# A change to a kernel

A Trainium2 kernel in raw Bass. Each change is traced through the code before it is run; then its result is given, and at the end why.

## The inputs

From the reference program:

~~~python
D_MODEL = 1024
BATCH = 1
SEQ = 256
DEPTH = 1
GLA_HEADS = 4
GLA_DK = 64
GLA_DV = 128
GLA_GATE_RANK = 16
GLA_GATE_TEMP = 16.0
GLA_CHUNK = 64
SWA_HEADS = 8
SWA_KV_HEADS = 2
SWA_HEAD_DIM = 64
SWA_WINDOW = 128
SWA_BLOCK = 128
PEER_HEADS = 8
PEER_N_KEYS = 128
PEER_N_EXPERTS = PEER_N_KEYS * PEER_N_KEYS
PEER_QUERY_DIM = 256
PEER_TOPK = 16
PEER_TOKEN_BLOCK = 128
RMS_EPS = 1e-6
GLA_QK_WIDTH = GLA_HEADS * GLA_DK
GLA_WIDTH = GLA_HEADS * GLA_DV
SWA_WIDTH = SWA_HEADS * SWA_HEAD_DIM
SWA_KV_WIDTH = SWA_KV_HEADS * SWA_HEAD_DIM
MIX_WIDTH = GLA_WIDTH + SWA_WIDTH
IN_WIDTH = 2 * GLA_QK_WIDTH + GLA_WIDTH + GLA_GATE_RANK + GLA_WIDTH + SWA_WIDTH + 2 * SWA_KV_WIDTH
DEPTH_2 = 2
N_HEADS = 8
HEAD_DIM = D_MODEL // N_HEADS
Q_LORA = 256
KV_LORA = 128
IDX_HEADS = 8
IDX_DIM = 64
IDX_TOPK_MAX = 256
N_KV_GROUPS = 2
HEADS_PER_GROUP = N_HEADS // N_KV_GROUPS
CMP_LEN = 32
CMP_STRIDE = 16
CMP_HID = 256
SLC_BLK = 64
N_SLC_MAX = 16
WIN = 512
D_FF = 4 * D_MODEL
Q_BLK = 128
def setup_inputs(seed=0):
    out = dict(first_inputs(seed))
    for name, value in second_inputs(seed + 1).items():
        if name != "x":
            out[name + "_2"] = value
    return out
def setup_inputs(seed=0):
    import zlib
    import numpy as np
    out = dict(_drawn_inputs(seed))
    spreads = {}
    factors = {'norm2_g': 3.291,
     'b_gla_alpha': 2.944,
     'gla_norm_g': 3.818,
     'swa_norm_g': 3.269,
     'g_attn_2': 2.708,
     'g_mlp_2': 15.709,
     'a_g_q_lat_2': 3.11,
     'a_g_kv_lat_2': 8.0,
     'a_g_k_idx_2': 3.164,
     'g_kv_shared_2': 200.0,
     'cmp_pos_k_2': 28.37,
     'g_final_2': 175.449,
     'cmp_pos_v_2': 64.0}
    for name, (base, spread) in spreads.items():
        noise = np.random.default_rng([zlib.crc32(name.encode()), seed]).standard_normal(out[name].shape)
        drawn = base * np.exp(spread * noise) if base else spread * noise
        out[name] = __import__('jax').numpy.asarray(drawn.astype(out[name].dtype))
    for name, factor in factors.items():
        out[name] = (out[name] * factor).astype(out[name].dtype)
    return out
~~~

## The kernel

This version passes the check below. Parts that the changes do not touch are left out, as marked.

~~~python
from contextlib import ExitStack
import concourse.bass as bass
from concourse import mybir
ALU = mybir.AluOpType
ACT = mybir.ActivationFunctionType
F32 = mybir.dt.float32
BF16 = mybir.dt.bfloat16
F32R = mybir.dt.float32r
U32 = mybir.dt.uint32
I32 = mybir.dt.int32
AX = mybir.AxisListType.X
P = 128
T = 256
TT = T // P
D = 1024
# ... lines 16 to 19 left out
GH, GK, GV, CHUNK, SUB = 4, 64, 128, 64, 16
# ... lines 21 to 24 left out
SH, SD = 8, 64
PH, NKEY, TOPK = 8, 128, 16
NH, HD = 8, 128
IH, IDIM, ITOP = 8, 64, 64
QL = 256
NB = 32
CL, CS, NCMP = 32, 16, 15
HID = 256
FF = 4096
BROW = 384
_COUNTS = [("w_in", 18), ("w_out", 8), ("peer_q", 16), ("peer_u", 128),
           ("peer_v", 128), ("a_in", 4), ("uq", 2), ("q_idx", 1), ("uk", 1), ("uv", 1), ("a_o", 8), ("mlp0", 64),
           ("kv", 8), ("kv_t", 4), ("w1k", 8), ("w1v", 8), ("w2", 1), ("b_in", 8), ("b_o", 8), ("mlp1", 64)]
SLOT, _n = {}, 0
for _name, _k in _COUNTS:
    SLOT[_name] = _n
    _n += _k
# ... lines 42 to 47 stand in the diff
for _name, _k in _USES:
    USE[_name] = _n
    _n += _k
SPLIT, _n = {}, 0
for _name, _k in _COUNTS:
# ... lines 53 to 58 stand in the diff
_COLS = [("b_ada", 48), ("n1", 8), ("n2", 8), ("b_alpha", 2), ("gla_g", 4), ("swa_g", 4), ("fin", 8),
         ("attn", 16), ("mlp", 16), ("q_lat", 2), ("kv_lat", 1), ("k_idx", 1), ("kv_sh", 8), ("fin2", 8),
         ("pos_k", 32), ("pos_v", 32)]
COL, _n = {}, 0
for _name, _k in _COLS:
    COL[_name] = _n
# ... lines 65 to 75 left out
        for k in ("swa", "dsa", "nsa")}
OUTNO = []
for _u in UNITS:
    OUTNO.append((OUTNO[-1] if OUTNO else -1) + (1 if _u[4] else 0))
SEMS = """inputs_loaded consts_made casts_made c_silu ada_used chain_dve chain_act chain_pool slots_used evacs alr_psum
# ... lines 81 to 88 stand in the diff
cmp_t_copied out_ready out_stored""".split()
def build(nc, xT_d, c_d, cols_d, ada_d, weights_d, small_d, alpha_d, keys_d, relb_d, onehot_d, sinks_d, out_d):
    ctx = ExitStack()
    with ctx:
        place = {"next": -(-nc.sbuf_base // 64) * 64}
        def sb(name, shape, dt=F32, offset=None):
            size = {F32: 4, F32R: 4, BF16: 2}[dt]
            for k in shape[1:]:
                size *= k
            assert offset is not None or place["next"] + size <= nc.sbuf_usable_end
            if offset is None:
                offset = place["next"]
                place["next"] += -(-size // 64) * 64
            where[name] = offset
            return nc.alloc_sbuf_tensor_at(name, shape, dt, offset=offset)
        where = {}
# ... lines 105 to 109 left out
        ring_hi = sb("ring_hi", [P, 2, D], F32R)
        big = sb("big", [P, NKEY, T])
        XT = sb("XT", [P, C, T])
        Xh, Xl = sb("Xh", [P, C, T], F32R), sb("Xl", [P, C, T], F32R)
        scr = sb("scr", [P, 2 * D])
        sq = sb("sq", [P, C, T])
        R = sb("R", [P, 3 * T])
        tk = sb("tk", [P, 2304])
        ones = sb("ones", [P, P])
        ident = sb("ident", [P, P])
        iota = sb("iota", [P, P])
        zeros = sb("zeros", [P, T], BF16)
        cols = sb("cols", [P, NCOL])
# ... lines 123 to 129 stand in the diff
        at = {"front": 0, "back": 0}
        def area(part, *dims):
            n = 1
            for d in dims:
                n *= d
            v = bigf[:, at[part]:at[part] + n]
            at[part] += -(-n // 16) * 16
            assert at[part] <= NKEY * T
            if len(dims) == 2:
                v = v.rearrange("p (a b) -> p a b", b=dims[1])
            elif len(dims) == 3:
                v = v.rearrange("p (a b c) -> p a b c", b=dims[1], c=dims[2])
# ... lines 142 to 159 stand in the diff
        qg, kg = area("front", HP, T), area("front", HP, T)
        rs = area("front", GH, T)
        qs, ks = area("front", 4, T), area("front", T)
        vg, vs = area("front", TT, GH, P), area("front", TT, P)
        zb, zab, zln, la = (area("front", HP, T) for _ in range(4))
        B = area("front", HP, T)
# ... lines 166 to 193 left out
        KV = area("back", 12, T)
# ... lines 195 to 209 left out
        HTb = area("back", C, T)
        act_h, act_l = area_r("act_h", 4, T), area_r("act_l", 4, T)
        pacc = ctx.enter_context(nc.psum_tensor("pacc", [P, C, T], F32))
        paccf = pacc[:, :, :].rearrange("p a b -> p (a b)")
# ... lines 214 to 219 stand in the diff
        def column(name, i=0):
            return cols[:, COL[name] + i:COL[name] + i + 1]
        def strided(view, dims):
            a = view.ap
            return bass.AP(tensor=view.tensor, offset=view.offset, ap=[list(a[0])] + [list(d) for d in dims])
        def spread(keys):
            a = keys.ap
            return bass.AP(tensor=keys.tensor, offset=keys.offset, ap=[list(a[0]), [1, 4], [0, P]])
        def score_psum(u):
# ... lines 229 to 234 stand in the diff
            return paccf[rows, (1024, 0)[w % 2]:(1024, 0)[w % 2] + P]
        def keys_of(u):
            return P if UNITS[u][1] == 0 else T
        def tick(g, per_round, base):
            return base if g is None else g * per_round + base
        halves = (slice(0, 512), slice(512, D))
        def split_high(act, name, k, g=None):
            n = SLOT[name] + k
            act.wait_ge(slot_full[n % RING], tick(g, BODY // RING * 16, 16 * (n // RING + 1)))
            act.wait_ge(s["slots_used"], tick(g, BODY, n - 1))
            for half in halves:
                nc.scalar.activation(ring_hi[:, n % 2, half], ring[:, n % RING, half], ACT.Copy).then_inc(s["split_hi"], 1)
        def split_low(eng, api, name, k, g=None):
            n = SLOT[name] + k
# ... lines 249 to 255 stand in the diff
            for k in range(RING):
                sp.dma_start(ring[:, k, :], weights_d[k, :, :]).then_inc(slot_full[k], 16)
            with sp.Fori(1, NSLOT // RING) as g:
                for k in range(RING):
                    sp.wait_ge(s["slots_used"], g * RING + (k + 1 - RING))
                    sp.dma_start(ring[:, k, :], weights_d[bass.ds(g * RING + k, 1), :, :].rearrange("a p n -> (a p) n"))\
                        .then_inc(slot_full[k], 16)
            sp.wait_ge(s["out_ready"], 1)
            sp.dma_start(out_d, sq[:, :, :].rearrange("p a b -> p (a b)")).then_inc(s["out_stored"], 16)
            sp.wait_ge(s["out_stored"], 16)
        @block.gpsimd
        def _(pool):
            n = [0]
            def step(ins):
                n[0] += 1
                ins.then_inc(s["chain_pool"], 1)
                pool.wait_ge(s["chain_pool"], n[0])
# ... lines 273 to 288 left out
            nc.gpsimd.affine_select(out=ndist, in_=ndist, compare_op=ALU.is_ge, fill=NEG, base=-1,
                                    pattern=[[1, T]], channel_multiplier=-1).then_inc(s["consts_made"], 1)
            with pool.Fori(1, MOD // ARING) as g:
                for k in range(ARING):
# ... lines 293 to 320 stand in the diff
                src = bass.AP(tensor=row_dram.tensor, offset=h * P * BROW + P - 1, ap=[[BROW - 1, P], [1, T]])
                pool.dma_start(Bt[:, h, :], src).then_inc(s["bias_loaded"], 16)
            pool.dma_start(small, small_d[:, :, 16:48]).then_inc(s["bias_loaded"], 16)
            step(nc.gpsimd.memset(cmask, 1.0))
# ... lines 325 to 344 left out
        def _(pe):
            mm = nc.tensor.matmul
            def wait_slot(n):
                pe.wait_ge(slot_full[n % RING], 16 * (n // RING + 1))
            def project(n, e, rhs):
                wait_slot(n)
                if e >= 2:
                    pe.wait_ge(s["evacs"], e - 1)
# ... lines 353 to 355 left out
                last.then_inc(s["slots_used"], 1)
            def project_tokens(n, e, lhs):
                wait_slot(n)
                pe.wait_ge(s["evacs"], e - 1)
# ... lines 360 to 363 left out
                last.then_inc(s["slots_used"], 1)
            def norm_sum(k, chunks=C):
                pe.wait_ge(s["squares"], k)
                for c in range(chunks):
# ... lines 368 to 374 stand in the diff
                return mm(out, ring_lo[:, n % RING, w], xh, start=False, stop=stop, skip_group_check=True)
            def up_slot(name, k, e, g, per_round, x=None):
                n = SLOT[name] + k
                pe.wait_ge(s["evacs"], tick(g, per_round, e - 1))
                for c in range(C):
                    if c % 4 == 0:
                        split_ready(name, k, c // 4, g)
                        if x is not None:
                            pe.wait_ge(s["x_split"], 2 * XSPLIT[x] + c // 4 + 1)
                    last = three(entry(e), n, slice(c * P, (c + 1) * P), Xh[:, c, :], Xl[:, c, :], c == 0, c == C - 1)
                last.then_inc(s["slots_used"], 1)
            def down_slot(name, k, xh, xl, g):
                n = SLOT[name] + k
                for m in range(C):
                    if m % 4 == 0:
                        split_ready(name, k, m // 4, g)
                    last = three(pacc[:, m, :], n, slice(m * P, (m + 1) * P), xh, xl, False, False)
                last.then_inc(s["slots_used"], 1)
            def attend(kind, query, keys, values, extra=None):
# ... lines 394 to 408 left out
                def products(u):
# ... lines 410 to 497 left out
            mm(pn[:, :], ones[:, :], sq[:, 2:4, :], start=True, stop=True).then_inc(s["sums"], 1)
# ... lines 499 to 516 left out
            def key_scores(i):
                pe.wait_ge(s["evacs"], USE["peer_q"] + i + 1)
                if i >= 4:
                    pe.wait_ge(s["peer_copied"], i - 3)
                for tt in range(TT):
                    last = mm(paccf[:, i % 4 * 512 + tt * P:i % 4 * 512 + (tt + 1) * P], sq[:, i % 4, tt * P:(tt + 1) * P],
                              keysT[:, (i % 2) * P:(i % 2 + 1) * P], start=True, stop=True)
                last.then_inc(s["peer_scored"], 1)
            for i in range(2 * PH):
                up_slot("peer_q", i, USE["peer_q"] + i, None, 0, "peer" if i == 0 else None)
# ... lines 527 to 533 stand in the diff
            for tt in range(TT):
                for q in range(3):
# ... lines 536 to 555 stand in the diff
                              skip_group_check=True)
                return last
            def close_acc():
                for b in range(2 * 4):
# ... lines 560 to 571 stand in the diff
            pe.wait_ge(s["normed"], NORM["attn0"])
            for i in range(4):
                project(SLOT["a_in"] + i, USE["a_in"] + i, HTb)
            pe.wait_ge(s["bias_loaded"], 16 * (NH + 1))
            for tt in range(TT):
# ... lines 577 to 579 left out
            last.then_inc(s["widx_psum"], 1)
# ... lines 581 to 584 left out
            mm(pm[:, :], ones[:, :], sq[:, 2:4, :], start=True, stop=True).then_inc(s["sums"], 1)
            pe.wait_ge(s["normed"], NORM["lat"])
            for i in range(2):
# ... lines 588 to 593 left out
                last.then_inc(s["slots_used"], 1)
            n, e = SLOT["q_idx"], USE["q_idx"]
            wait_slot(n)
            pe.wait_ge(s["evacs"], e)
# ... lines 598 to 601 left out
            last.then_inc(s["slots_used"], 1)
# ... lines 603 to 610 left out
            last.then_inc(s["slots_used"], 1)
            pe.wait_ge(s["evacs"], e + 2)
# ... lines 613 to 629 left out
            last.then_inc(s["slots_used"], 1)
            for i in range(C):
                up_slot("a_o", i, USE["a_o"] + i, None, 0, "a_o" if i == 0 else None)
            def mlp(name):
# ... lines 634 to 637 left out
                pe.wait_ge(s["x_split"], 2 * XSPLIT[name] + 2)
# ... lines 639 to 653 left out
            for kv in range(2):
                for i in range(8):
# ... lines 656 to 660 left out
                    last.then_inc(s["slots_used"], 1)
# ... lines 662 to 677 left out
            last.then_inc(s["slots_used"], 1)
# ... lines 679 to 713 left out
        def _(act):
            n = [0]
            def step(ins):
                n[0] += 1
                ins.then_inc(s["chain_act"], 1)
                act.wait_ge(s["chain_act"], n[0])
            def f(out, in_, func, **k):
                return nc.scalar.activation(out, in_, func, **k)
# ... lines 722 to 734 left out
            def attend(kind, out_of):
# ... lines 736 to 750 left out
                def outs(u):
                    if UNITS[u][5]:
                        rows, dst = out_of(u)
# ... lines 754 to 764 left out
            for dst, src in ((cs, c_d.partition_broadcast(P)), (XT[:, :, :], xT_d), (cols[:, :], cols_d), (walr, small_d[:, :, 0:16]),
                             (walpha[0:16, :], alpha_d), (keysT, keys_d), (relb[0:NB, :], relb_d),
                             (oneh[0:NB, :], onehot_d), (sinks[:, :], sinks_d.partition_broadcast(P))):
                act.dma_start(dst, src).then_inc(s["inputs_loaded"], 16)
# ... lines 769 to 772 left out
            for h in range(NH):
                act.wait_ge(s["row_psum"], h + 1)
                f(brow[:, h, :], (pm, pn)[h % 2][:, 0:BROW], ACT.Copy).then_inc(s["row_copied"], 1)
# ... lines 776 to 779 left out
            f(alr[0:16, :], pm[0:16, 0:T], ACT.Copy).then_inc(s["alr_copied"], 1)
# ... lines 781 to 787 left out
            for i in range(18):
                e = USE["w_in"] + i
                src = entry(e)
# ... lines 791 to 811 left out
            f(kp, kp, ACT.Exp, scale=inv).then_inc(s["ex_done"], 1)
            act.wait_ge(s["kl_psum"], 1)
            f(klT, paccf[:, 512:1024].rearrange("p (a b c) -> p a b c", a=HP, b=TT), ACT.Copy).then_inc(s["kl_copied"], 1)
            act.wait_ge(s["intra_psum"], 1)
            for par in range(2):
                dst = og.rearrange("p h (a b t) -> p h a b t", a=2, b=2)[:, :, :, par, :]
# ... lines 818 to 824 left out
            f(Rg[:, 512:1024], pn[:, :], ACT.Sqrt, scale=1.0 / GV, bias=eps[:, 0:1]).then_inc(s["roots"], 1)
# ... lines 826 to 841 left out
            act.wait_ge(s["x_ready"], 1)
# ... lines 843 to 847 left out
            def scores_copy(i):
                act.wait_ge(s["peer_scored"], i + 1)
                if i >= 4:
                    act.wait_ge(s["peer_read"], i - 3)
                f(scr[:, i % 4 * T:(i % 4 + 1) * T], paccf[:, i % 4 * 512:i % 4 * 512 + T], ACT.Copy)\
                    .then_inc(s["peer_copied"], 1)
            for i in range(2 * PH):
# ... lines 855 to 858 left out
                evac(SLOT["peer_q"] + i, sq[:, i % 4, :], entry(USE["peer_q"] + i))
                if i >= 2:
                    scores_copy(i - 2)
            scores_copy(2 * PH - 2)
# ... lines 863 to 882 stand in the diff
            Rl = R[:, 0:768].rearrange("p (q t) -> p q t", q=3)
            for tt in range(TT):
# ... lines 885 to 904 stand in the diff
            act.wait_ge(s["x_ready"], 3)
            squares(XT[:, :, :], sq[:, :, :])
            root(NORM["attn0"])
            for i in range(4):
                evac(SLOT["a_in"] + i, (cq[:, 0, :], cq[:, 1, :], ckv, ki)[i], entry(USE["a_in"] + i))
            act.wait_ge(s["evacs"], USE["a_in"] + 4)
# ... lines 911 to 913 left out
            act.wait_ge(s["widx_psum"], 1)
            f(wi, pm[:, 0:TT * IH].rearrange("p (a b) -> p a b", a=TT), ACT.Copy,
              scale=float(IH) ** -0.5 * float(IDIM) ** -0.5).then_inc(s["widx_copied"], 1)
            act.wait_ge(s["sums"], NORM["lat"])
            f(R[:, 0:T], pn[:, 0:T], ACT.Sqrt, scale=1.0 / QL, bias=eps[:, 0:1])
            f(R[:, T:3 * T], pm[:, :], ACT.Sqrt, scale=1.0 / P, bias=eps[:, 0:1]).then_inc(s["roots"], 1)
            for i in range(2):
                act.wait_ge(s["slots_used"], SLOT["uq"] + i + 1)
                last = f(qT[:, 4 * i:4 * i + 4, :], pacc[:, 4 * i:4 * i + 4, :], ACT.Copy)
            last.then_inc(s["q_copied"], 1)
            act.wait_ge(s["slots_used"], SLOT["q_idx"] + 1)
            for j in range(2):
                f(qi[:, 2 * j:2 * j + 2, :], pu[:, (USE["q_idx"] + j) % 2, :].rearrange("p (a b) -> p a b", a=2), ACT.Copy)\
                    .then_inc(s["evacs"], 1)
            act.wait_ge(s["ckv_psum"], 1)
            f(ckvT, pn[:, 0:T].rearrange("p (a b) -> p a b", a=TT), ACT.Copy).then_inc(s["ckv_copied"], 1)
            act.wait_ge(s["slots_used"], SLOT["uk"] + 1)
            f(qa, pacc[:, :, :], ACT.Copy, scale=float(HD) ** -0.5).then_inc(s["qabs_copied"], 1)
# ... lines 932 to 939 left out
            act.wait_ge(s["slots_used"], SLOT["uv"] + 1)
# ... lines 941 to 943 left out
            def mlp(name, x_no, tiles):
                act.wait_ge(s["x_ready"], x_no)
# ... lines 946 to 949 left out
                def hidden_tile(k, g=None):
                    j, done = k % 4, (k // BODY) * 4 + k % 4
                    act.wait_ge(s["slots_used"], tick(g, BODY, SLOT[name] + k + 1))
                    f(relu_t[:, j, :], entry(USE[name] + j), ACT.Relu).then_inc(s["evacs"], 1)
                    act.wait_ge(s["evacs"], tick(g, 4, USE[name] + done + 1))
                    f(act_t[:, j, :], relu_t[:, j, :], ACT.Square).then_inc(s["act_f32"], 1)
                    act.wait_ge(s["act_f32"], tick(g, 4, tiles + done + 1))
                    f(act_h[:, j, :], act_t[:, j, :], ACT.Copy).then_inc(s["act_hi"], 1)
# ... lines 958 to 971 left out
            act.wait_ge(s["x_ready"], 5)
# ... lines 973 to 983 left out
            for kv in range(2):
                act.wait_ge(s["slots_used"], SLOT[("w1k", "w1v")[kv]] + 8)
                f(hgelu[0:2 * NCMP, kv, :], (pm, pn)[kv][0:2 * NCMP, 0:HID], ACT.Gelu_apprx_tanh).then_inc(s["hid_gelu"], 1)
            act.wait_ge(s["hid_psum"], 1)
            f(hid.rearrange("p a b c -> p (a b) c"),
              paccf[:, 0:P].rearrange("p (a c) -> p a c", c=32)[:, :, 0:2 * NCMP], ACT.Copy).then_inc(s["hid_copied"], 1)
            act.wait_ge(s["slots_used"], SLOT["w2"] + 1)
            f(kc, pm[:, 64:64 + 2 * NCMP], ACT.Copy).then_inc(s["kc_copied"], 1)
# ... lines 992 to 998 left out
            f(gates, pm[:, 0:TT * 24].rearrange("p (a b) -> p a b", a=TT), ACT.Exp, scale=-1.0).then_inc(s["gate_exp"], 1)
# ... lines 1000 to 1002 left out
            f(pcT, pm[:, 0:T].rearrange("p (a b) -> p a b", a=TT), ACT.Copy).then_inc(s["cmp_t_copied"], 1)
# ... lines 1004 to 1015 left out
        def _(dve):
            v = nc.vector
            n = [0]
            def step(ins):
                n[0] += 1
                ins.then_inc(s["chain_dve"], 1)
                dve.wait_ge(s["chain_dve"], n[0])
# ... lines 1023 to 1120 left out
            for par in range(2):
                dst = pm_sb.rearrange("p (a b) c d -> p a b c d", b=2)[:, :, par, :, :]
# ... lines 1123 to 1141 left out
            for par in range(2):
                src = paccf[:, 512 + par * 512:1024 + par * 512].rearrange("p (a t) -> p a t", a=2)[:, :, CHUNK:T]
                dst = ogh[:, :, par, CHUNK:T]
# ... lines 1145 to 1153 left out
            v.tensor_tensor(og, og, rs, ALU.mult).then_inc(s["gla_done"], 1)
# ... lines 1155 to 1169 left out
            v.tensor_copy(stats[:, 0:1], stats[:, 0:1]).then_inc(s["normed"], 1)
            x_low("w_out", os_, 1)
            def residual(name, gate=None):
                for i in range(C):
# ... lines 1174 to 1176 left out
                    dve.wait_ge(s["slots_used"], SLOT[name] + i + 1)
                    if gate is None:
                        v.tensor_tensor(XT[:, i, :], entry(e), XT[:, i, :], ALU.add).then_inc(s["evacs"], 1)
                    else:
                        v.scalar_tensor_tensor(XT[:, i, :], entry(e), gate(i), XT[:, i, :], ALU.mult, ALU.add)\
                            .then_inc(s["evacs"], 1)
                dve.wait_ge(s["evacs"], USE[name] + C)
                v.tensor_copy(stats[:, 0:1], stats[:, 0:1]).then_inc(s["x_ready"], 1)
# ... lines 1185 to 1194 left out
            lists = tk[:, 1536:2304].rearrange("p (q a c) -> p q a c", q=3, a=TT)
            sqf = sq[:, :, :].rearrange("p a b -> p (a b)")
# ... lines 1197 to 1210 left out
            for i in range(2 * PH):
                h, half = i // 2, i % 2
                dve.wait_ge(s["peer_copied"], i + 1)
                best16([(scr[:, i % 4 * T + tt * P:i % 4 * T + (tt + 1) * P], vv[:, tt, half, h, :], iu[:, tt, half, h, :],
                         sqf[:, 1024 + tt * P:1024 + (tt + 1) * P]) for tt in range(TT)]).then_inc(s["peer_read"], 1)
                dve.wait_ge(s["peer_read"], i + 1)
            step(v.tensor_copy(tk[:, 512:1024], tk[:, 512:1024].bitcast(U32)))
            cand = scr[:, :]
            for tt in range(TT):
                a = strided(tk[:, tt * 256:tt * 256 + 1], [[16, PH], [1, 16], [0, 16]])
                b = strided(tk[:, tt * 256 + 128:tt * 256 + 129], [[16, PH], [0, 16], [1, 16]])
                step(v.tensor_tensor(cand.rearrange("p (a b c) -> p a b c", a=PH, b=16), a, b, ALU.add))
                step(best16([(cand[:, h * 256:(h + 1) * 256], gs[:, tt, h, :], ci[:, tt, h, :],
                              sqf[:, h * 256:(h + 1) * 256]) for h in range(PH)]))
            cif = tk[:, 1280:1536].bitcast(U32)
# ... lines 1226 to 1241 stand in the diff
            v.tensor_tensor(g3, g3, strided(mx[:, 0:1], [[1, 16], [0, 16]]), ALU.subtract).then_inc(s["gate_logits"], 1)
            dve.wait_ge(s["gates_exp"], 1)
            step(v.tensor_reduce(mx, g3, AX, ALU.add))
            step(v.reciprocal(mx, mx))
# ... lines 1246 to 1284 stand in the diff
                                              ALU.mult, ALU.add)
            last.then_inc(s["x_ready"], 1)
            dve.wait_ge(s["x_ready"], 2)
            scaled(XT, XT, [column("fin", c) for c in range(C)], NORM["fin"]).then_inc(s["x_ready"], 1)
            dve.wait_ge(s["x_ready"], 3)
            v.tensor_copy(stats[:, 0:1], stats[:, 0:1]).then_inc(s["normed"], 1)
# ... lines 1291 to 1299 left out
            for i in range(TT * IH):
# ... lines 1301 to 1303 left out
                if i % IH:
                    dve.wait_ge(s["rel_added"], i)
                    v.scalar_tensor_tensor(score[:, tt, 0:L], rel[:, i % 4, 0:L], wi[:, tt, h:h + 1], score[:, tt, 0:L],
                                           ALU.mult, ALU.add).then_inc(s["rel_added"], 1)
# ... lines 1308 to 1311 left out
            for r in range(ITOP // 8):
                for tt in range(TT):
                    L = (tt + 1) * P
                    src = score if r == 0 else work
                    last = v.max(top8[:, tt, :], src[:, tt, 0:L])
                step(last)
                for tt in range(TT):
                    L = (tt + 1) * P
                    src = score if r == 0 else work
# ... lines 1321 to 1327 left out
            def dsa_bias(u, S, ps):
# ... lines 1329 to 1331 left out
                v.tensor_tensor(S, S, selb[:, tt, 0:L], ALU.add).then_inc(s["att_biased"], 1)
# ... lines 1333 to 1337 left out
            def mlp_out(name, k):
# ... lines 1339 to 1341 left out
                def hidden_low(k, g=None):
                    done = (k // BODY) * 4 + k % 4 + (0 if name == "mlp0" else FF // P)
                    dve.wait_ge(s["act_hi"], tick(g, 4, done + 1))
# ... lines 1345 to 1359 left out
                dve.wait_ge(s["acc_done"], k)
                v.tensor_tensor(XT[:, :, :], pacc[:, :, :], XT[:, :, :], ALU.add).then_inc(s["x_ready"], 1)
                dve.wait_ge(s["x_ready"], 5 if name == "mlp0" else 7)
            mlp_out("mlp0", 2)
            step(scaled(HS, XT, [column("kv_sh", c) for c in range(C)], NORM["attn1"]))
            v.tensor_copy(stats[:, 0:1], stats[:, 0:1]).then_inc(s["hs_ready"], 1)
# ... lines 1366 to 1374 left out
            dve.wait_ge(s["evacs"], USE["kv"] + 4)
            for kv in range(2):
                for g in range(2):
                    src = strided(KV[:, 2 * kv + g, 0:1], [[1, CL], [CS, NCMP]])
# ... lines 1379 to 1384 left out
            for j in range(2):
                for g in range(2):
                    src = strided(hid[:, 1, j, g * NCMP:g * NCMP + 1], [[0, 4], [1, NCMP]])
# ... lines 1388 to 1434 left out
def kernel(**inputs):
# ... lines 1436 to 1446 left out
    w_out = a["w_out"][0]
    w_out = np.concatenate([w_out[:512], w_out[512:].reshape(SH, SD, D)[pair].reshape(512, D)])
# ... lines 1449 to 1502 left out
~~~

## The check

Each version is built for the chip and then run in the instruction-level simulator with its race detector on. The run must end, and the outputs must be finite and agree with the reference within bounds. A version can fail by a data race, a semaphore race, a deadlock, NaN or inf, wrong values, a read of memory that it has not written, or a refusal by the build. The simulator fills memory that was never written with NaN and refuses most reads of bytes that still belong to an earlier tile.

## Change 1, to the kernel above

~~~diff
--- before.py
+++ after.py
@@ -42,6 +42,8 @@
 NSLOT = _n
 MOD = 6 * C
 ARING = 4
+GATED_FROM = 40
+GROUPS = T // 4
 _USES = [("w_in", 18), ("w_out", 8), ("peer_q", 16), ("peer_u", 128), ("a_in", 4), ("q_idx", 2), ("a_o", 8),
          ("mlp0", 32), ("kv", 12), ("b_in", 8), ("b_o", 8), ("mlp1", 32)]
 USE, _n = {}, 0
@@ -53,6 +55,12 @@
     if _name in ("w_out", "peer_q", "peer_u", "peer_v", "a_o", "mlp0", "kv", "b_in", "b_o", "mlp1"):
         SPLIT[_name] = _n
         _n += _k
+LOW, _n = {}, {"split_lo": 0, "split_lo_pool": 0}
+for _name, _k in _COUNTS:
+    if _name in SPLIT:
+        _sem = "split_lo_pool" if _name in ("peer_q", "peer_u") else "split_lo"
+        LOW[_name] = (_sem, _n[_sem])
+        _n[_sem] += _k
 XSPLIT = {n: i for i, n in enumerate(["w_out", "peer", "a_o", "mlp0", "kv", "b_in", "b_o", "mlp1"])}
 KV_TILES = (0, 1, 2, 3, 4, 5, 8, 9, 6, 7, 10, 11)
 BODY = 8
@@ -81,8 +89,8 @@
 alr_copied z_psum squares sums roots normed la_parts ex_ready ex_done gla_ops kl_psum kl_copied gla_scores
 gla_scores_masked state_psum states_ready intra_psum inter_psum intra_copied gla_o_ready gla_done att_scored
 att_biased att_max att_exp att_normed att_transposed att_copied att_pv att_out peer_scored peer_copied
-peer_read split_hi split_lo x_hi x_split slice_hi slice_lo act_f32 act_hi gate_logits gates_exp lists_ready
-lists_psum lists_copied first_keys onehot_a onehot_b gated products combined acc_done x_ready widx_psum
+peer_read split_hi split_lo split_lo_pool x_hi x_split slice_hi slice_lo act_f32 act_hi gate_logits gates_exp lists_ready
+lists_psum lists_copied ones_set onehots products combined weighted acc_done x_ready widx_psum
 widx_copied rel_psum rel_relu rel_added causal_done relb_spread row_psum row_copied row_stored bias_loaded
 bias_ready q_copied qabs_copied ckv_psum ckv_copied act_tiles hs_ready windows_ready hid_gelu hid_psum
 hid_copied hid_spread kc_copied vc_ready gate_psum gate_exp cmp_psum cmp_shifted cmp_exp cmp_ready cmp_t
@@ -123,7 +131,6 @@
         mod = sb("mod", [P, 48])
         gain = sb("gain", [P, 2 * C])
         eps = sb("eps", [P, 1])
-        first = sb("first", [P, 16])
         stats = sb("stats", [P, 16])
         sinks = sb("sinks", [P, SH])
         bigf = big[:, :, :].rearrange("p a b -> p (a b)")
@@ -142,18 +149,20 @@
             elif len(dims) == 4:
                 v = v.rearrange("p (a b c d) -> p a b c d", b=dims[1], c=dims[2], d=dims[3])
             return v
+        vh = sb("vh", [P, 2, T], F32R, where["sq"])
+        vl = sb("vl", [P, 2, T], F32R, where["sq"] + 2 * T * 4)
         def area_r(name, *dims):
             n = dims[0] * dims[1]
             offset = where["big"] + 4 * at["back"]
             at["back"] += n
             return sb(name, [P, *dims], F32R, offset)[:, :, :]
         HTf = area("front", C, T)
+        keysT = area("front", 2 * P)
         brow = area("front", NH, BROW)
         early = brow.rearrange("p a b -> p (a b)")
         Rg, Psw = early[:, 0:D], early[:, D:D + 4 * 288].rearrange("p (a b) -> p a b", b=288)
         aring = area("front", ARING, D)
         cs = area("front", D)
-        keysT = area("front", 2 * P)
         walr = area("front", C, 16)
         walpha = area("front", 256)
         alr = area("front", T)
@@ -214,6 +223,7 @@
         pu = ctx.enter_context(nc.psum_tensor("pu", [P, 2, 512], F32))
         pm = ctx.enter_context(nc.psum_tensor("pm", [P, 512], F32))
         pn = ctx.enter_context(nc.psum_tensor("pn", [P, 512], F32))
+        iota_ps = paccf[:, 3 * 512:3 * 512 + P]
         row_dram = nc.dram_tensor("bias_row", (NH, P, BROW), F32, kind="Internal").ap()
         def slot(n):
             return ring[:, n % RING, :]
@@ -229,6 +239,8 @@
             return (pm[:, 0:T], pn[:, 0:T], pu[:, 0, 0:T], pu[:, 1, 0:T])[u % 4]
         def entry(e):
             return pu[:, e % 2, 0:T]
+        def slab_psum(k):
+            return (paccf[:, 0:T], paccf[:, 1024:1024 + T])[k % 2] if k < GATED_FROM + GROUPS else (pm, pn)[k % 2][:, 0:T]
         def turned_psum(u):
             return paccf[:, (512, 1536)[u % 2]:(512, 1536)[u % 2] + T]
         def out_psum(w, rows):
@@ -249,7 +261,7 @@
             for j, half in enumerate(halves):
                 eng.wait_ge(s["split_hi"], tick(g, 2 * BODY, 2 * (SPLIT[name] + k) + j + 1))
                 api.tensor_tensor(ring_lo[:, n % RING, half], ring[:, n % RING, half],
-                                  ring_hi[:, n % 2, half], ALU.subtract).then_inc(s["split_lo"], 1)
+                                  ring_hi[:, n % 2, half], ALU.subtract).then_inc(s[LOW[name][0]], 1)
         block = ctx.enter_context(nc.Block())
         @block.sync
         def _(sp):
@@ -293,28 +305,14 @@
                     pool.wait_ge(s["ada_used"], g * ARING + (k + 1 - ARING))
                     pool.dma_start(aring[:, k, :], ada_d[bass.ds(g * ARING + k, 1), :, :].rearrange("a p n -> (a p) n"))\
                         .then_inc(ada_full[k], 16)
+            pool.wait_ge(s["x_split"], 2 * XSPLIT["w_out"] + 2)
+            nc.gpsimd.memset(big[:, GATED_FROM:NKEY, :], 1.0).then_inc(s["ones_set"], 1)
             pool.wait_ge(s["slots_used"], SLOT["peer_q"])
             for i in range(2 * PH):
                 split_low(pool, nc.gpsimd, "peer_q", i)
             with pool.Fori(0, NKEY // BODY) as g:
                 for k in range(BODY):
                     split_low(pool, nc.gpsimd, "peer_u", k, g)
-            pool.wait_ge(s["lists_copied"], 1)
-            nc.gpsimd.tensor_copy(first[:, 4:8], R[:, 4:8]).then_inc(s["first_keys"], 1)
-            nc.gpsimd.memset(first[:, 0:4], 0.0).then_inc(s["onehot_a"], 1)
-            with pool.Fori(0, T // 16) as g:
-                for q in (1, 3):
-                    pool.wait_ge(s["products"], g * 4 + q)
-                    pool.wait_ge(s["first_keys"], g * 2 + (q + 1) // 2)
-                    pool.wait_ge(s["onehot_a"], g * 2 + (q + 1) // 2)
-                    nxt = (q + 2) % 4
-                    nc.gpsimd.tensor_copy(first[:, 4 * nxt:4 * nxt + 4], R[:, bass.ds(g * 16 + (q + 2) * 4, 4)])\
-                        .then_inc(s["first_keys"], 1)
-                    for k in range(4):
-                        j = q * 4 + k
-                        last = nc.gpsimd.tensor_scalar(sq[:, j // 2, j % 2 * P:(j % 2 + 1) * P], iota[:, :],
-                                                       first[:, j:j + 1], None, ALU.is_equal)
-                    last.then_inc(s["onehot_a"], 1)
             pool.wait_ge(s["x_ready"], 2)
             pool.wait_ge(s["row_stored"], 16)
             for h in range(NH):
@@ -368,7 +366,8 @@
                     last = mm(pn[:, 0:T], ones[:, :], sq[:, c, :], start=(c == 0), stop=(c == chunks - 1))
                 last.then_inc(s["sums"], 1)
             def split_ready(name, k, half, g):
-                pe.wait_ge(s["split_lo"], tick(g, 2 * BODY, 2 * (SPLIT[name] + k) + half + 1))
+                sem, before = LOW[name]
+                pe.wait_ge(s[sem], tick(g, 2 * BODY, 2 * (before + k) + half + 1))
             def three(out, n, w, xh, xl, start, stop):
                 mm(out, ring_hi[:, n % 2, w], xh, start=start, stop=False, skip_group_check=True)
                 mm(out, ring_hi[:, n % 2, w], xl, start=False, stop=False, skip_group_check=True)
@@ -527,7 +526,7 @@
                 if i >= 1:
                     key_scores(i - 1)
             key_scores(2 * PH - 1)
-            with pe.Fori(0, NKEY // BODY) as g:
+            with pe.Fori(0, GATED_FROM // BODY) as g:
                 for k in range(BODY):
                     up_slot("peer_u", k, USE["peer_u"] + k, g, BODY)
             pe.wait_ge(s["lists_ready"], 1)
@@ -536,20 +535,20 @@
                     bank = (pm, pn)[tt]
                     last = nc.tensor.transpose(bank[:, q * P:(q + 1) * P], tk[:, 1536 + (q * TT + tt) * P:
                                                1536 + (q * TT + tt + 1) * P], ident[:, :])
-                    if tt == 1 and q < 2:
-                        last.then_inc(s["products"], 1)
             last.then_inc(s["lists_psum"], 1)
-            with pe.Fori(0, T // 16) as g:
-                for q in range(4):
-                    if q % 2:
-                        pe.wait_ge(s["onehot_a"], g * 2 + (q + 3) // 2)
-                    pe.wait_ge(s["gated"], g * 4 + (q + 1))
-                    pe.wait_ge(s["combined"], g * 4 + (q + 1))
-                    for k in range(4):
-                        j = q * 4 + k
-                        last = mm((pm, pn)[q % 2][:, k * P:(k + 1) * P], sq[:, j // 2, j % 2 * P:(j % 2 + 1) * P],
+            with pe.Fori(GATED_FROM // BODY, (GATED_FROM + GROUPS) // BODY) as g:
+                for k in range(BODY):
+                    up_slot("peer_u", k, USE["peer_u"] + k, g, BODY)
+                    pe.wait_ge(s["onehots"], tick(g, BODY, k - GATED_FROM + 1))
+                    pe.wait_ge(s["combined"], tick(g, BODY, k - GATED_FROM + 1))
+                    for i in range(4):
+                        j = k % 4 * 4 + i
+                        last = mm((pm, pn)[k % 2][:, i * P:(i + 1) * P], sq[:, j // 2, j % 2 * P:(j % 2 + 1) * P],
                                   scr[:, j * P:(j + 1) * P], start=True, stop=True)
                     last.then_inc(s["products"], 1)
+            with pe.Fori((GATED_FROM + GROUPS) // BODY, NKEY // BODY) as g:
+                for k in range(BODY):
+                    up_slot("peer_u", k, USE["peer_u"] + k, g, BODY)
             def open_acc():
                 for b in range(2 * 4):
                     last = mm(paccf[:, b * T:(b + 1) * T], zeros[:, 0:P], zeros[:, :], start=(b % 2 == 0), stop=False,
@@ -560,12 +559,13 @@
                     last = mm(paccf[:, b * T:(b + 1) * T], zeros[:, 0:P], zeros[:, :], start=False, stop=True,
                               skip_group_check=True)
                 last.then_inc(s["acc_done"], 1)
-            pe.wait_ge(s["combined"], T // 4 + 2)
+            pe.wait_ge(s["combined"], GROUPS + 2)
+            pe.wait_ge(s["weighted"], GROUPS + 2)
             open_acc()
             with pe.Fori(0, NKEY // BODY) as g:
                 for k in range(BODY):
                     pe.wait_ge(s["slice_lo"], g * BODY + (k + 1))
-                    down_slot("peer_v", k, Xh[:, k % 2, :], Xl[:, k % 2, :], g)
+                    down_slot("peer_v", k, vh[:, k % 2, :], vl[:, k % 2, :], g)
             close_acc()
             norm_sum(NORM["fin"])
             norm_sum(NORM["attn0"])
@@ -863,20 +863,22 @@
             scores_copy(2 * PH - 1)
             act.wait_ge(s["row_stored"], 16)
             def expert_tile(k, g=None):
-                n = SLOT["peer_u"] + k
-                act.wait_ge(s["slots_used"], tick(g, BODY, n + 1))
+                act.wait_ge(s["slots_used"], tick(g, BODY, SLOT["peer_u"] + k + 1))
                 dst = big[:, k, :] if g is None else big[:, bass.ds(g * BODY + k, 1), :]
                 f(dst, entry(USE["peer_u"] + k), ACT.Gelu).then_inc(s["evacs"], 1)
+            def gated_tile(k, place, g=None):
+                act.wait_ge(s["slots_used"], tick(g, BODY, SLOT["peer_u"] + k + 1))
+                act.wait_ge(s["weighted"], tick(g, BODY, k - GATED_FROM + 1))
+                f(place, entry(USE["peer_u"] + k), ACT.Gelu).then_inc(s["evacs"], 1)
+            def value_slice(k, g=None):
+                src = big[:, k, :] if g is None else big[:, bass.ds(g * BODY + k, 1), :]
+                f(vh[:, k % 2, :], src, ACT.Copy).then_inc(s["slice_hi"], 1)
             split_high(act, "peer_u", 0)
             split_high(act, "peer_u", 1)
-            with act.Fori(0, NKEY // BODY - 1) as g:
+            with act.Fori(0, GATED_FROM // BODY) as g:
                 for k in range(BODY):
                     split_high(act, "peer_u", k + 2, g)
                     expert_tile(k, g)
-            for k in range(NKEY - BODY, NKEY):
-                if k + 2 < NKEY:
-                    split_high(act, "peer_u", k + 2)
-                expert_tile(k)
             act.wait_ge(s["gate_logits"], 1)
             f(tk[:, 1024:1280], tk[:, 1024:1280], ACT.Exp).then_inc(s["gates_exp"], 1)
             act.wait_ge(s["lists_psum"], 1)
@@ -885,20 +887,26 @@
                 last = f(Rl[:, :, tt * P:(tt + 1) * P],
                          (pm, pn)[tt][:, 0:3 * P].rearrange("p (q t) -> p q t", q=3), ACT.Copy)
             last.then_inc(s["lists_copied"], 1)
-            act.wait_ge(s["lists_copied"], 1)
-            with act.Fori(0, T // 16) as g:
-                for q in range(4):
-                    act.wait_ge(s["onehot_b"], g * 4 + (q + 1))
-                    for k in range(4):
-                        j = q * 4 + k
-                        last = f(scr[:, j * P:(j + 1) * P], scr[:, j * P:(j + 1) * P], ACT.Copy,
-                                 scale=R[:, bass.ds(g * 16 + (j + 2 * T), 1)])
-                    last.then_inc(s["gated"], 1)
-            act.wait_ge(s["combined"], T // 4 + 2)
-            with act.Fori(0, NKEY // BODY) as g:
+            with act.Fori(GATED_FROM // BODY, (GATED_FROM + GROUPS) // BODY) as g:
                 for k in range(BODY):
-                    split_high(act, "peer_v", k, g)
-                    f(Xh[:, k % 2, :], big[:, bass.ds(g * BODY + k, 1), :], ACT.Copy).then_inc(s["slice_hi"], 1)
+                    split_high(act, "peer_u", k + 2, g)
+                    gated_tile(k, slab_psum(k), g)
+            act.wait_ge(s["combined"], GROUPS + 2)
+            for k in range(GATED_FROM + GROUPS, NKEY):
+                if k + 2 < NKEY:
+                    split_high(act, "peer_u", k + 2)
+                else:
+                    value_slice(k + 2 - NKEY)
+                    split_high(act, "peer_v", k + 2 - NKEY)
+                gated_tile(k, slab_psum(k))
+            act.wait_ge(s["weighted"], NKEY - GATED_FROM + 2)
+            with act.Fori(0, NKEY // BODY - 1) as g:
+                for k in range(BODY):
+                    split_high(act, "peer_v", k + 2, g)
+                    value_slice(k + 2, g)
+            for k in range(NKEY - BODY, NKEY - 2):
+                split_high(act, "peer_v", k + 2)
+                value_slice(k + 2)
             act.wait_ge(s["x_ready"], 2)
             squares(XT[:, :, :], sq[:, :, :])
             root(NORM["fin"])
@@ -1226,16 +1234,20 @@
             step(v.tensor_scalar(tk[:, 0:256].bitcast(U32), cif, 4, None, ALU.logical_shift_right))
             step(v.tensor_scalar(tk[:, 256:512].bitcast(U32), cif, 15, None, ALU.bitwise_and))
             step(v.tensor_copy(tk[:, 0:512], tk[:, 0:512].bitcast(U32)))
+            step(v.tensor_copy(iota_ps, iota[:, :]))
             for q in range(2):
                 for tt in range(TT):
-                    oh = sqf.rearrange("p (a b) -> p a b", b=16)
-                    p_b = strided(tk[:, q * 256 + tt * P:q * 256 + tt * P + 1], [[1, P], [0, 16]])
-                    it = strided(iota[:, 0:1], [[0, P], [1, 16]])
-                    step(v.tensor_tensor(oh, p_b, it, ALU.is_equal))
-                    key = strided(tk[:, 512 + tt * 256 + q * 128:513 + tt * 256 + q * 128], [[16, PH], [0, 16], [1, 16]])
-                    oh4 = sqf.rearrange("p (a b c) -> p a b c", a=PH, b=16)
-                    step(v.tensor_tensor(oh4, oh4, key, ALU.mult))
-                    step(v.tensor_reduce(lists[:, q, tt, :], oh, AX, ALU.add))
+                    for h in range(0, PH, 4):
+                        oh = paccf[:, 0:1024].rearrange("p (a b) -> p a b", b=16)
+                        r0 = q * 256 + tt * P + h * 16
+                        p_b = strided(tk[:, r0:r0 + 1], [[1, 64], [0, 16]])
+                        it = strided(iota_ps[:, 0:1], [[0, 64], [1, 16]])
+                        step(v.tensor_tensor(oh, p_b, it, ALU.is_equal))
+                        k0 = 512 + tt * 256 + q * 128 + h * 16
+                        key = strided(tk[:, k0:k0 + 1], [[16, 4], [0, 16], [1, 16]])
+                        oh4 = paccf[:, 0:1024].rearrange("p (a b c) -> p a b c", a=4, b=16)
+                        step(v.tensor_tensor(oh4, oh4, key, ALU.mult))
+                        step(v.tensor_reduce(lists[:, q, tt, h * 16:(h + 4) * 16], oh, AX, ALU.add))
             g3 = tk[:, 1024:1280].rearrange("p (a b) -> p a b", b=16)
             mx = scr[:, 0:16]
             step(v.tensor_copy(mx, strided(tk[:, 1024:1025], [[16, TT * PH]])))
@@ -1246,39 +1258,67 @@
             v.tensor_tensor(lists[:, 2, :, :].rearrange("p a (h k) -> p (a h) k", k=16), g3,
                             strided(mx[:, 0:1], [[1, 16], [0, 16]]), ALU.mult).then_inc(s["lists_ready"], 1)
             dve.wait_ge(s["lists_copied"], 1)
-            def onehot_b(q, g=None):
-                if q % 2 == 0:
-                    keys = R[:, q * 4:q * 4 + 4] if g is None else R[:, bass.ds(g * 16 + q * 4, 4)]
-                    v.tensor_tensor(sq[:, q % 4 * 2:q % 4 * 2 + 2, :].rearrange("p a (b n) -> p (a b) n", b=2),
-                                    strided(iota[:, 0:1], [[0, 4], [1, P]]), spread(keys), ALU.is_equal)
-                r0 = T + q * 4
-                keys = R[:, r0:r0 + 4] if g is None else R[:, bass.ds(g * 16 + r0, 4)]
-                dst = scr[:, q % 4 * 512:(q % 4 + 1) * 512].rearrange("p (a b) -> p a b", a=4)
-                v.tensor_tensor(dst, strided(iota[:, 0:1], [[0, 4], [1, P]]), spread(keys), ALU.is_equal)\
-                    .then_inc(s["onehot_b"], 1)
-            def combine(q, g=None):
-                dve.wait_ge(s["products"], tick(g, 4, q + 3))
-                w = (big[:, :, q * 4:q * 4 + 4] if g is None else big[:, :, bass.ds(g * 16 + q * 4, 4)])
-                w = w.rearrange("p e t -> p t e")
-                v.tensor_tensor(w, (pm, pn)[q % 2][:, :].rearrange("p (t e) -> p t e", t=4), w, ALU.mult)\
+            def listed(q, j, g, n=4):
+                r0 = q * T + 4 * j
+                return R[:, r0:r0 + n] if g is None else R[:, bass.ds(g * 4 * BODY + (r0 - 4 * GATED_FROM), n)]
+            def first_keys(j, g=None):
+                v.tensor_tensor(sq[:, j % 4 * 2:j % 4 * 2 + 2, :].rearrange("p a (b n) -> p (a b) n", b=2),
+                                strided(iota_ps[:, 0:1], [[0, 4], [1, P]]), spread(listed(0, j, g)), ALU.is_equal)
+            def second_keys(j, g=None):
+                for i in range(4):
+                    last = v.tensor_scalar(scr[:, (j % 4 * 4 + i) * P:(j % 4 * 4 + i + 1) * P], iota_ps,
+                                           listed(1, j, g, 4)[:, i:i + 1], listed(2, j, g, 4)[:, i:i + 1],
+                                           ALU.is_equal, ALU.mult)
+                last.then_inc(s["onehots"], 1)
+            def combine(j, g=None):
+                dve.wait_ge(s["products"], tick(g, BODY, j + 1 - (GATED_FROM if g is not None else 0)))
+                w = big[:, :, j * 4:j * 4 + 4] if g is None else big[:, :, bass.ds(g * 4 * BODY + (4 * j - 4 * GATED_FROM), 4)]
+                dve.wait_ge(s["weighted"], tick(g, BODY, j + 2 - (GATED_FROM if g is not None else 0)))
+                v.tensor_tensor(w, (pm, pn)[j % 2][:, :].rearrange("p (t e) -> p e t", t=4), w, ALU.mult)\
                     .then_inc(s["combined"], 1)
+            def weigh(k, place, g=None):
+                dve.wait_ge(s["evacs"], tick(g, BODY, USE["peer_u"] + k + 1))
+                w = big[:, k, :] if g is None else big[:, bass.ds(g * BODY + k, 1), :].rearrange("p a b -> p (a b)")
+                v.tensor_tensor(w, place, w, ALU.mult).then_inc(s["weighted"], 1)
+            def slice_low(k, g=None):
+                dve.wait_ge(s["slice_hi"], tick(g, BODY, k + 1))
+                src = big[:, k, :] if g is None else big[:, bass.ds(g * BODY + k, 1), :].rearrange("p a b -> p (a b)")
+                v.tensor_tensor(vl[:, k % 2, :], src, vh[:, k % 2, :], ALU.subtract).then_inc(s["slice_lo"], 1)
             v.tensor_copy(stats[:, 0:1], stats[:, 0:1]).then_inc(s["combined"], 2)
-            onehot_b(0)
-            onehot_b(1)
-            with dve.Fori(0, T // 16 - 1) as g:
-                for q in range(4):
-                    onehot_b(q + 2, g)
-                    combine(q, g)
-            for q in range(T // 4 - 4, T // 4):
-                if q + 2 < T // 4:
-                    onehot_b(q + 2)
-                combine(q)
-            with dve.Fori(0, NKEY // BODY) as g:
+            v.tensor_copy(stats[:, 1:2], stats[:, 1:2]).then_inc(s["weighted"], 2)
+            dve.wait_ge(s["ones_set"], 1)
+            first_keys(0)
+            second_keys(0)
+            first_keys(1)
+            second_keys(1)
+            with dve.Fori(GATED_FROM // BODY, (GATED_FROM + GROUPS) // BODY - 1) as g:
                 for k in range(BODY):
-                    split_low(dve, v, "peer_v", k, g)
-                    dve.wait_ge(s["slice_hi"], g * BODY + (k + 1))
-                    v.tensor_tensor(Xl[:, k % 2, :], big[:, bass.ds(g * BODY + k, 1), :].rearrange("p a b -> p (a b)"),
-                                    Xh[:, k % 2, :], ALU.subtract).then_inc(s["slice_lo"], 1)
+                    combine(k, g)
+                    first_keys(k + 2, g)
+                    dve.wait_ge(s["combined"], tick(g, BODY, k - GATED_FROM + 3))
+                    weigh(k, slab_psum(k), g)
+                    second_keys(k + 2, g)
+            for j in range(GROUPS - BODY, GROUPS):
+                combine(j)
+                if j + 2 < GROUPS:
+                    first_keys(j + 2)
+                dve.wait_ge(s["combined"], j + 3)
+                weigh(GATED_FROM + j, slab_psum(GATED_FROM + j))
+                if j + 2 < GROUPS:
+                    second_keys(j + 2)
+            for k in range(GATED_FROM + GROUPS, NKEY):
+                if k + 2 >= NKEY:
+                    slice_low(k + 2 - NKEY)
+                    split_low(dve, v, "peer_v", k + 2 - NKEY)
+                weigh(k, slab_psum(k))
+            dve.wait_ge(s["weighted"], NKEY - GATED_FROM + 2)
+            with dve.Fori(0, NKEY // BODY - 1) as g:
+                for k in range(BODY):
+                    split_low(dve, v, "peer_v", k + 2, g)
+                    slice_low(k + 2, g)
+            for k in range(NKEY - BODY, NKEY - 2):
+                split_low(dve, v, "peer_v", k + 2)
+                slice_low(k + 2)
             dve.wait_ge(s["acc_done"], 1)
             for i in range(C):
                 last = v.scalar_tensor_tensor(XT[:, i, :], pacc[:, i, :], mod[:, 40 + i:41 + i], XT[:, i, :],
~~~

### Trace

1. The diff, hunk by hunk.
 - Constants GATED_FROM=40 and GROUPS=64.
 - `LOW` splits the low-part counter in two: `split_lo_pool` for peer_q and peer_u, `split_lo` for the rest.
 - Semaphores: `ones_set`, `onehots`, `weighted` and `split_lo_pool` are new; `first_keys`, `onehot_a`, `onehot_b` and `gated` go.
 - Tile `first` goes. `vh` and `vl` alias `sq`. `keysT` moves directly behind `HTf`.
 - `iota_ps` is in bank 3. `slab_psum` is banks 0/2, later pm/pn.
 - Pool: memset of slabs 40..127 to 1.0; one-hot work removed.
 - PE: peer_u in three loops, products in the middle one; peer_v reads vh/vl.
 - ACT: gated tiles into PSUM, early value slices.
 - DVE: lists through PSUM, one-hots, combine, weigh, early peer_v parts.

2. `LOW` counts. split_lo_pool: peer_q starts at 0, peer_u at 16. PE waits `tick(g, 16, 2*(16+k)+half+1)`; at g=0, k=0 that is 33, and peer_q's 16 slots give 32 increments before it. At g=5 the value is 80 higher, for 40 slots. split_lo: w_out 0, peer_v 8. Peer_v's first wait is 17, after w_out's 16. Each counter then has one engine in this phase. Agrees.

3. Memory. HTf takes floats 0..2047 of big, keysT 2048..2303, brow 2304..5375, aring 5376..9471, cs 9472..10495. The memset starts at 40*256=10240. At its old place keysT would have started at 10240; at the new one it is clear of the memset. Does expert tile 8 (2048..2303) destroy keysT early? It waits for a peer_u slot, which PE issues after `key_scores(2 * PH - 1)`, and matmuls complete in order. Closed. cs's last 256 floats and the gated-attention areas do lie in the memset. The wait `x_split >= 2` comes after both halves of w_out's input are split, so after og and os_. The readers of cs stand in left-out lines; nothing printed puts one after that wait.

4. vh is 2*256*4 = 2048 bytes, so vl begins at sq+2048: chunks 0-1 and 2-3, disjoint. Who used sq before? The one-hots of products. ACT waits `combined >= 66` before `value_slice(0)`; combine 63 waited for products 64. Closed. Both writers store F32R for the matmul.

5. PSUM legality. The Trainium skill's PSUM page allows a VectorE instruction one tensor input from PSUM. `oh` compare: tk with iota_ps, one. Multiply: oh4 with the SBUF key, one. first_keys: iota_ps with R. second_keys: iota_ps with pointer scalars, which do not count. combine and weigh: one PSUM input and big. All writes are fp32. GpSimd touches only big. The list scratch is 64*16=1024 floats, banks 0-1; each piece fills `lists` with 64 entries at h=0 and h=4, all 128.

6. Bank reuse. Bank 3 last held scores_copy(15); DVE waited `peer_copied` 16 before writing iota_ps. Slab banks 0/2: ACT's tile 40 waits weighted >= 5*8-39 = 1, given by the initial +2 after the lists are done. Tile 42 waits 3, which weigh(40) supplies. Adjacent tiles use different banks, and bank 3 is read by DVE alone. No collision.

7. Group loop, g=5..11 on DVE. listed: offset g*32+(r0-160); at g=5, j=2, q=0 it is 8, correct. Maximum: 352+(512+36-160)+4 = 744, within 768. combine(0) waits products 40-39 = 1 and weighted 2, the initial value. combine(1) waits weighted 3, which is weigh(40). weigh(40) waits combined 3, which is combine(0). The overlapping read-modify-writes of big therefore wait on completion both ways, as the VectorE page demands of a read after write on that engine. Tail j=56..63: loads up to 57 exist from the loop, and 58..63 are made in the tail.

8. Is the result right when a slab is weighed before later groups combine? Each element begins as 1, is multiplied once by its token's gate and once by its gelu; order does not matter. Slabs 0..39 hold gelu before `lists_copied`, which ACT increments afterwards. The matmul output is (t e), rearranged to `p e t`, shape [128,128,4], equal to w's.

9. One-hot overwrite: first_keys(k+2) writes slot (k+2)%4, last read by product k-2; combine(k) has waited for k+1 products. Product k waits onehots k+1 and combined k+1; at k=2 that is 3, combine(0), freeing pm. Closed.

10. Is there a cycle? Up(k) needs evacs through k-2; gated(k) needs weigh(k-2); weigh(k-2) needs combine(k-2) and gated(k-2); product(k) needs second_keys(k), after weigh(k-2). All point backwards. ACT's combined 66 needs product 63, after up(103), whose high split came at tile 101 and whose evacs come from tile 102. It runs through.

11. Hand-over to pm/pn at k=104: ACT waited combined 66, so both banks are read out; tile 104 waits weighted 65, weigh(102). At 126, ACT does value_slice(0), then a high split waiting for up(126), which needs evac 124, present. DVE waits for these before weigh(126); gated(126) needs only weigh(124). At 127 the pattern repeats with up(127), needing 125. No cycle.

12. Peer_v. ACT's split_high(k+2) waits for slots_used through down(k), then overwrites vh[k%2]; vl follows `slice_hi` k+3. Slices 2..127 wait weighted 90 = 88+2. Loops cover 2..121 and the tail 122..127. open_acc waits combined 66 and weighted 66, that is weigh(103), so banks 0/2 are read out, and iota_ps's last reader is earlier on DVE. Closed.

13. Forecast: every printed wait meets its producer and no fault is found. The riskiest new access is the ones memset over the old front areas, closed by `pool.wait_ge(s["x_split"], 2 * XSPLIT["w_out"] + 2)`; some risk stays in the left-out readers. It should pass.

Verdict before the run: it passes the check (chance of passing: 82 in 100).

### Result

The version passed the check. It also gave the right result on a Trainium2 chip.

## Why change 1 passed

A near version failed with a semaphore race:

~~~text
SemaphoreRace: DVE (I-8736) increments semaphore 145:split_lo from 304 to 305 and is not ordered after PE (I-2489)'s wait for it >= 303, which can be met by Pool (I-340) (incremented it to 303) and also by this update: on hardware the wait may pass after either.
~~~

From that version to this one:

~~~diff
--- before.py
+++ after.py
@@ -56,4 +56,10 @@
         SPLIT[_name] = _n
         _n += _k
+LOW, _n = {}, {"split_lo": 0, "split_lo_pool": 0}
+for _name, _k in _COUNTS:
+    if _name in SPLIT:
+        _sem = "split_lo_pool" if _name in ("peer_q", "peer_u") else "split_lo"
+        LOW[_name] = (_sem, _n[_sem])
+        _n[_sem] += _k
 XSPLIT = {n: i for i, n in enumerate(["w_out", "peer", "a_o", "mlp0", "kv", "b_in", "b_o", "mlp1"])}
 KV_TILES = (0, 1, 2, 3, 4, 5, 8, 9, 6, 7, 10, 11)
@@ -84,5 +90,5 @@
 gla_scores_masked state_psum states_ready intra_psum inter_psum intra_copied gla_o_ready gla_done att_scored
 att_biased att_max att_exp att_normed att_transposed att_copied att_pv att_out peer_scored peer_copied
-peer_read split_hi split_lo x_hi x_split slice_hi slice_lo act_f32 act_hi gate_logits gates_exp lists_ready
+peer_read split_hi split_lo split_lo_pool x_hi x_split slice_hi slice_lo act_f32 act_hi gate_logits gates_exp lists_ready
 lists_psum lists_copied ones_set onehots products combined weighted acc_done x_ready widx_psum
 widx_copied rel_psum rel_relu rel_added causal_done relb_spread row_psum row_copied row_stored bias_loaded
@@ -256,5 +262,5 @@
                 eng.wait_ge(s["split_hi"], tick(g, 2 * BODY, 2 * (SPLIT[name] + k) + j + 1))
                 api.tensor_tensor(ring_lo[:, n % RING, half], ring[:, n % RING, half],
-                                  ring_hi[:, n % 2, half], ALU.subtract).then_inc(s["split_lo"], 1)
+                                  ring_hi[:, n % 2, half], ALU.subtract).then_inc(s[LOW[name][0]], 1)
         block = ctx.enter_context(nc.Block())
         @block.sync
@@ -361,5 +367,6 @@
                 last.then_inc(s["sums"], 1)
             def split_ready(name, k, half, g):
-                pe.wait_ge(s["split_lo"], tick(g, 2 * BODY, 2 * (SPLIT[name] + k) + half + 1))
+                sem, before = LOW[name]
+                pe.wait_ge(s[sem], tick(g, 2 * BODY, 2 * (before + k) + half + 1))
             def three(out, n, w, xh, xl, start, stop):
                 mm(out, ring_hi[:, n % 2, w], xh, start=start, stop=False, skip_group_check=True)
~~~

It could most easily have broken where two engines make low splits at once. This change has DVE run `split_low(dve, v, "peer_v", k + 2 - NKEY)` before `weigh(126)`, while Pool and PE may still be on the last peer_u slot.

With one shared counter, peer_u slot 127, first half, waits for 2*(24+127)+0+1 = 303. Slots before peer_v supply 2*152 = 304, so DVE's first peer_v increment is 304 to 305, as in the message. ACT's peer_v split 0 waits only until peer_u slot 126 is used, so nothing orders DVE's increment after PE's wait for 303 in slot 127, or after Pool's increment to 303. The slot is read off the arithmetic, which matches the message exactly.

`LOW` gives peer_q and peer_u to `split_lo_pool`, and `then_inc(s[LOW[name][0]], 1)` and `pe.wait_ge(s[sem], ...)` follow it. Peer_u's last waits become 2*(16+127)+1 = 287 and 288, which only Pool's increments reach. Peer_v's first wait on `split_lo` is 17, after w_out's 16.

The rule comes from the message: an increment that could also meet a wait, and that the wait did not count, must be ordered after the wait or after the increments that it counted. The other new overlaps in this phase are held by `evacs`, `products`, `onehots`, `combined`, `weighted`, `slice_hi`, `slice_lo` and `slots_used`, among others, as printed.

The trace in hindsight. Step 2 decided it: "Each counter then has one engine in this phase". It did not show the danger removed, the early peer_v increment beside PE's wait in peer_u slot 127; step 11 traced that overlap for cycles only.

Step 10 is false in "whose evacs come from tile 102": up(103) waits for `e - 1`, evacuations through tile 101. The conclusion stands. Step 5 is too narrow in "GpSimd touches only big": Pool also runs `split_low` on `ring`, `ring_hi` and `ring_lo`. These are SBUF tiles too, so the PSUM conclusion stands.

Step 3 rested on left-out readers of `cs` and the old front areas. The pass, and the right result on a chip, settle that doubt for this kernel.

To carry over. When a change lets a second engine start its share of a counted sequence early, check whether its first increment can occur before the consumer has passed its last waits on the first engine's share of the same semaphore, with nothing ordering it after the increments that those waits count.
